# A change to a kernel

A Trainium2 kernel in raw Bass. Each change is traced through the code before it is run; then its result is given, and at the end why.

## The inputs

From the reference program:

~~~python
D_MODEL = 1024
BATCH = 1
SEQ = 256
DEPTH = 1
DEC_BATCH = 8
DEC_SEQ = 4
PAST_LEN = 1024
PAGE_SIZE = 128
MIX_W = D_MODEL
POOL_W = MIX_W // 2
POOL_WINDOWS = (2, 4, 8, 16)
N_POOL_GROUPS = 4
POOL_GW = POOL_W // N_POOL_GROUPS
POOL_STATE = 15
ATT_W = MIX_W - POOL_W
HEAD_DIM = 128
N_HEADS = ATT_W // HEAD_DIM
IDX_HEADS = 8
IDX_DIM = 64
TOPK_MAX = 256
ROPE_THETA = 10000.0
Q_BLOCK = 128
N_KEYS = 128
N_EXPERTS = N_KEYS * N_KEYS
PEER_HEADS = 8
PEER_TOPK = 16
PEER_QDIM = 256
PEER_HALF = PEER_QDIM // 2
PEER_BLOCK = 128
EPS = 1e-6
SPLIT_SIZES = (POOL_W, N_HEADS * HEAD_DIM, HEAD_DIM, HEAD_DIM, IDX_HEADS * IDX_DIM, IDX_DIM, IDX_HEADS)
IN_W = POOL_W + N_HEADS * HEAD_DIM + 2 * HEAD_DIM + IDX_HEADS * IDX_DIM + IDX_DIM + IDX_HEADS
kernel_name = "hybrid_pool_dsa_peer_step"
_drawn_inputs = setup_inputs
def setup_inputs(seed: int = 0) -> dict:
    key = jax.random.key(seed)
    ks = jax.random.split(key, 24)
    f32 = jnp.float32
    n_pages = PAST_LEN // PAGE_SIZE
    n_used = DEC_BATCH * n_pages
    n_pool = (n_used * 5 + 3) // 4
    nrm = lambda k, shape, s: jax.random.normal(k, shape, f32) * s
    perm = jax.random.permutation(ks[0], n_pool)[:n_used]
    return {
        "x_prompt": nrm(ks[1], (BATCH, SEQ, D_MODEL), 1.0),
        "x_sample": nrm(ks[2], (DEC_BATCH, DEC_SEQ, D_MODEL), 1.0),
        "cache_k": nrm(ks[3], (DEPTH, n_pool, PAGE_SIZE, HEAD_DIM), 1.0),
        "cache_v": nrm(ks[4], (DEPTH, n_pool, PAGE_SIZE, HEAD_DIM), 1.0),
        "cache_ik": nrm(ks[5], (DEPTH, n_pool, PAGE_SIZE, IDX_DIM), 1.0),
        "state_pool": nrm(ks[6], (DEPTH, DEC_BATCH, POOL_STATE, POOL_W), 1.0),
        "page_table": perm.reshape(DEC_BATCH, n_pages).astype(jnp.int32),
        "norm1_g": 1.0 + nrm(ks[7], (DEPTH, D_MODEL), 0.02),
        "w_in": nrm(ks[8], (DEPTH, D_MODEL, IN_W), D_MODEL ** -0.5),
        "q_norm_g": 1.0 + nrm(ks[9], (DEPTH, HEAD_DIM), 0.02),
        "k_norm_g": 1.0 + nrm(ks[10], (DEPTH, HEAD_DIM), 0.02),
        "w_pool": nrm(ks[11], (DEPTH, N_POOL_GROUPS, POOL_GW, POOL_GW), POOL_GW ** -0.5),
        "pool_scale": 1.0 + nrm(ks[12], (DEPTH, POOL_W), 0.1),
        "w_o": nrm(ks[13], (DEPTH, MIX_W, D_MODEL), MIX_W ** -0.5),
        "norm2_g": 1.0 + nrm(ks[14], (DEPTH, D_MODEL), 0.02),
        "w_pq": nrm(ks[15], (DEPTH, D_MODEL, PEER_HEADS * PEER_QDIM), D_MODEL ** -0.5),
        "sub_keys": nrm(ks[16], (DEPTH, PEER_HEADS, 2, N_KEYS, PEER_HALF), PEER_HALF ** -0.5),
        "expert_u": nrm(ks[17], (DEPTH, N_EXPERTS, D_MODEL), D_MODEL ** -0.5),
        "expert_v": nrm(ks[18], (DEPTH, N_EXPERTS, D_MODEL), 0.35),
    }
def setup_inputs(seed=0):
    import zlib
    import numpy as np
    out = dict(_drawn_inputs(seed))
    spreads = {}
    factors = {'q_norm_g': 5.968, 'norm2_g': 2.8}
    for name, (base, spread) in spreads.items():
        noise = np.random.default_rng([zlib.crc32(name.encode()), seed]).standard_normal(out[name].shape)
        drawn = base * np.exp(spread * noise) if base else spread * noise
        out[name] = __import__('jax').numpy.asarray(drawn.astype(out[name].dtype))
    for name, factor in factors.items():
        out[name] = (out[name] * factor).astype(out[name].dtype)
    return out
~~~

## The kernel

This version passes the check below. Parts that the changes do not touch are left out, as marked.

~~~python
from contextlib import ExitStack
import numpy as np
import concourse.bass as bass
from concourse import mybir
ALU = mybir.AluOpType
ACT = mybir.ActivationFunctionType
AX = mybir.AxisListType.X
F32 = mybir.dt.float32
F32R = mybir.dt.float32r
BF16 = mybir.dt.bfloat16
I32 = mybir.dt.int32
U32 = mybir.dt.uint32
P = 128
# ... lines 14 to 17 left out
TAKEN = -3e38
WINDOWS = (2, 4, 8, 16)
def shape_constants(SEQ, DB, DS, PAST, NH, HD, IH, ID, NST):
    NT = SEQ + DB * DS
    pos = np.concatenate([np.arange(SEQ), np.tile(PAST + np.arange(DS), DB)]).astype(np.float32)
# ... lines 23 to 68 left out
def hybrid_kernel(nc, x_t, cache_kt, cache_v, cache_ikt, state_pool, page_table, gain_cols, head_gains,
# ... lines 70 to 73 left out
    DB, NPG = page_table.shape
    SEQ = k_prompt.shape[2]
    DS = k_sample.shape[2]
    D = x_t.shape[0] * x_t.shape[1]
    HD, PAGE = cache_kt.shape[2:]
    ID = cache_ikt.shape[2]
    NPOOL = cache_kt.shape[1]
    PAST = NPG * PAGE
    NST, PW = state_pool.shape[2:]
    NG = w_pool.shape[1]
    NH = (D - PW) // HD
# ... lines 85 to 87 left out
    ZQ = IN_W // 4
    IH = (IN_W - PW - NH * HD - 2 * HD - ID) // (ID + 1)
    TK = 16
    KC = D // P
    NS = DB * DS
    NT = SEQ + NS
    TILES = ((0, P), (P, P), (SEQ, NS))
    KEYS = PAST + DS
    KSEL_P = min(256, SEQ // 4)
    KSEL_S = min(256, KEYS // 4)
# ... lines 98 to 105 left out
    assert SEQ == 2 * P and NS == 32 and D == 8 * P and PAGE == P and HD == P and NK == P and NG == 4
    assert DS == 4 and DB == 8 and IH == 8 and ID == 64 and NH == 4 and RH == 8 and NPG == 8
    ctx = ExitStack()
    psum = ctx.enter_context(nc.psum_tensor("psum", [P, 8, BANK], F32))
# ... lines 110 to 118 left out
    def take(name, shape, dt=F32):
        n = (int(np.prod(shape[1:])) * (2 if dt == BF16 else 4) + 31) // 32 * 8
        t = at(name, cur[0], shape, dt)
        cur[0] += n
        return t
# ... lines 124 to 138 left out
    kT = take("kT", [P, DB, PAST])
    ikT = at("ikT", F0, [ID, DB, PAST])
# ... lines 141 to 175 left out
    q_hi_c = at("q_hi_c", W0, [P, 3, KC, P], F32R)
    prob_p = take("prob_p", [P, NH, SEQ])
    sr_s = at("sr_s", cur[0], [P, 4, NK])
    h_rows = at("h_rows", cur[0], [NS, D])
# ... lines 180 to 196 left out
    cur[0] = F0 + NK * NT
    hT = at("hT", cur[0], [P, KC, NT])
    cat_lo = at("cat_lo", cur[0], [P, KC, SEQ], F32R)
    cat_p = at("cat_p", cur[0], [P, NG, SEQ])
    cur[0] += KC * NT
    sq = at("sq", cur[0], [P, KC, NT])
    log_s = at("log_s", cur[0], [P, 2, KEYS])
    QK = PAST // 4
    QW = QK + 1
    SEL = cur[0]
    score4 = at("score4", D0 + NG * NT, [P, QW])
    above4 = at("above4", D0, [P, QW])
    equal4 = at("equal4", D0 + 264, [P, QW])
    rank4 = at("rank4", D0 + 528, [P, QK])
    rel_s = take("rel_s", [P, 2, 4, QW])
    work4 = at("work4", SEL, [P, QW])
    sorted4 = at("sorted4", SEL + 264, [P, QK])
    other2 = at("other2", SEL + 520, [2 * NS, QK])
    pairs2 = [at(f"pairs2_{i}", SEL + 776 + 256 * i, [2 * NS, QK]) for i in range(2)]
    cur[0] += 8
    q_hi_ab = take("q_hi_ab", [P, 2, KC, P], F32R)
    qkT = take("qkT", [P, NH + 1, NT])
# ... lines 219 to 224 stand in the diff
    iq_s = take("iq_s", [64, DB, IH, DS])
    q_ring = at("q_ring", cur[0], [P, 2, SEQ])
    fold = take("fold", [P, 2, P])
    fold_iw = take("fold_iw", [NS, 2, P])
    pnewT = take("pnewT", [NS, 2, P])
    rstd_a = take("rstd_a", [P, NT])
    rstd_b = take("rstd_b", [P, NT])
    ik_new = take("ik_new", [64, NS])
    w_fold = take("w_fold", [P, 2, NS])
    pnew = take("pnew", [P, 2, NS])
    assert cur[0] <= F0 + NK * NT + 10 * D
    cur[0] = F0 + NK * NT + 10 * D
    rope_tmp = take("rope_tmp", [P, 4, (NH + 1) * HD // 2])
    head_sq = take("head_sq", [P, NH + 1, HD])
    idx_tmp = take("idx_tmp", [P, 4, (IH + 1) * ID // 2])
    gain5 = take("gain5", [P, NH + 1, HD])
    rope = take("rope", [P, 3, HD + ID])
    cat_s = at("cat_s", F0 + NK * NT + 10 * D + 4352, [P, KC, NS])
    iota = take("iota", [P, P])
    assert cur[0] <= F0 + NK * NT + 10 * D + 2 * KC * NT
    cur[0] = F0 + NK * NT + 10 * D + 2 * KC * NT
    pages = take("pages", [1, DB * NPG], I32)
# ... lines 247 to 249 left out
    ones = take("ones", [P, P])
# ... lines 251 to 272 left out
    raw_more = at("raw_more", cur[0] + 2 * D, [P, 2, KC, P])
    lo_more = at("lo_more", cur[0] + 2 * D, [P, 2, KC, P], F32R)
    i_pair = at("i_pair", cur[0], [P, 2, NB, 2, NU], F32R)
    rows_in = take("rows_in", [P, 2, D])
    w_high = at("w_high", cur[0] + D, [P, SEQ], F32R)
    w_ratio = at("w_ratio", cur[0] + D + SEQ, [P, SEQ])
    w_floor = at("w_floor", cur[0] + D + 2 * SEQ, [P, SEQ])
    cur[0] += 2 * D
# ... lines 281 to 288 left out
    H0 = cur[0]
    h_split = take("h_split", [P, KC, 2, SEQ], F32R)
    u_low = take("u_low", [P, 2, SEQ])
    cur[0] = H0
    x_res = take("x_res", [P, KC, NT])
    h_wide = take("h_wide", [P, D])
    y_acc = take("y_acc", [P, D])
    y_out = at("y_out", F0, [P, 2, D])
    assert cur[0] <= H0 + 2 * KC * SEQ + 2 * SEQ
    fab_ps = psum[:, 0, P:P + 2 * RH * TK].rearrange("p (c n) -> p c n", c=2)
    iota_ps = psum[:, 0, 0:P]
    top_ps = psum[:, 0, 3 * P:3 * P + 3 * RH].rearrange("p (t h) -> p t h", t=3)
    sum_ps = psum[:, 0, 3 * P + 3 * RH:3 * P + 6 * RH].rearrange("p (t h) -> p t h", t=3)
    sib_ps = psum[:, 1, 0:RSLOTS * TK].rearrange("p (r a) -> p r a", a=TK)
    fab_int = psum[:, 1, RSLOTS * TK:RSLOTS * TK + 2 * RH * TK].bitcast(U32).rearrange("p (c n) -> p c n", c=2)
    x1_save = nc.dram_tensor("x1_save", [P, KC, NT], F32, kind="Internal").ap()
    h_save = nc.dram_tensor("h_save", [NS, D], F32, kind="Internal").ap()
    S = Named(nc, ctx)
    w_slice_in = [ctx.enter_context(nc.semaphore(f"w_slice_in{i}")) for i in range(SLICES)]
    row_in = [ctx.enter_context(nc.semaphore(f"row_in{i}")) for i in range(2)]
    v_more_in = [ctx.enter_context(nc.semaphore(f"v_more_in{i}")) for i in range(2)]
# ... lines 310 to 317 stand in the diff
        return q_hi_ab[:, q] if q < 2 else q_hi_c[:, (q - 2) % 3]
    def q_low(r):
        return q_lo[:, (KC + r) % SLICES]
    def bc(ap, axis, n):
        a = ap.unsqueeze(axis)
        shape = list(a.shape)
        shape[axis] = n
        return a.to_broadcast(shape)
    FRONT = 16
    SPAN = (P, SEQ)
    W_IK = (28, 16, 20)
    K_SP = 44
    V_SP = 24
    V_OVER = 3 * NPG
    K_POOL = DB * NPG - K_SP
    UNITS = ((0, 2), (0, 3), (0, 1), (1, 2), (1, 3), (1, 1), (0, 0), (1, 0))
    CHUNKS = (0, 2, 4, 6, 1, 3, 5, 7)
    EXP_AT = 32
    SLOT_BANKS = (7, 6, 1)
    SLOTS_AT = 44
    G_AT = 48
# ... lines 339 to 390 left out
    def rs_copy(act, copy, q4):
        act.wait_ge(S["rs_psum"], 4 * q4 + 4)
        for t in range(2):
            a = copy(sr[:, t, 4 * q4:4 * q4 + 4, :].rearrange("p a b -> p (a b)"), psum[:, 4 + t, :])
        a.then_inc(S["rs_copied"], 1)
    with nc.Block() as block:
        @block.sync
        def _(sp):
# ... lines 399 to 409 left out
            def load_slice(q):
                old = q - SLICES
                if old >= Q_SAMPLE:
                    sp.wait_ge(S["rq_s_psum"], (old - Q_SAMPLE) // 4 + 1)
                elif old >= Q_PQ:
                    sp.wait_ge(S["rq_psum"], old - Q_PQ + 1)
                elif old >= 4:
                    sp.wait_ge(S["wo_psum"], 2 * (old - 4) + 2)
                elif old >= 0:
                    sp.wait_ge(S["wo_half"], old + 1)
                src = w_o_half[q] if q < Q_PQ else w_pq_cols[(q - Q_PQ) % RSLOTS]
                sp.dma_start(w_slice[:, q % SLICES], src).then_inc(w_slice_in[q % SLICES], 16)
# ... lines 422 to 428 left out
            for q in range(0, EARLY):
                load_slice(q)
# ... lines 431 to 433 left out
            for q in range(EARLY, 4):
                load_slice(q)
            def v_loads(i, n):
                page_loads(sp, DB * NPG - V_SP + i, cache_v, v_cache[:].rearrange("p b n d -> p (b n d)"), HD,
                           S["v_in_sp"], n)
            k_loads(24, K_SP - 24)
            load_slice(4)
            sp.wait_ge(S["log_p_psum"], 2)
            v_loads(0, 4)
            for i in range(1, 4):
                load_slice(4 + i)
                v_loads(4 * i, 4)
            for q in range(8, 12):
                load_slice(q)
            v_loads(16, V_SP - 16)
            sp.wait_ge(S["zp_copied"], 8)
            sp.wait_ge(S["rope_done"], 3)
            sp.wait_ge(S["idx_rope_done"], 3)
            for outs, col, w in ((( k_prompt, k_sample), O_K, HD), ((v_prompt, v_sample), O_V, HD),
                                 ((ik_prompt, ik_sample), O_IK, ID)):
                for t, (t0, n) in enumerate(TILES):
# ... lines 455 to 465 stand in the diff
                sp.dma_start(w_o_sb[:, i].rearrange("p a k j -> p (a k) j"), w_o_half[i]).then_inc(S["w_o_in"], 16)
            for q in range(22, Q_SAMPLE):
                load_slice(q)
            def load_u(row, slot):
                sp.dma_start(w_raw[:, slot], expert_ut[bass.ds(row, 1)].rearrange("a p c j -> p (a c) j")
                             ).then_inc(w_in_ring[slot], 16)
            def load_v(v):
                r = v % V_RING
                if v >= V_RING:
                    sp.wait_ge(S["prod_done"], NU + v - V_RING + 1)
                elif r < RING:
# ... lines 477 to 484 stand in the diff
            for n in range(FRONT):
                sp.wait_ge(S["prod_done"], n + 1)
                load_u(n + RING, n % RING)
                if n % 4 == 1 and n < 12:
                    q = Q_SAMPLE + SLICES * (n // 4 + 1)
                    for i in range(SLICES):
                        load_slice(q + i)
                if n == 8:
                    sp.wait_ge(S["rows_copied"], 2)
                    sp.dma_start(h_save, h_rows[:]).then_inc(S["h_saved"], 16)
                if n == 11:
                    sp.dma_start(x1_save, xT[:]).then_inc(S["x1_saved"], 16)
            with sp.Fori(FRONT // RING + 1, G_AT // RING) as m:
                for s in range(RING):
                    sp.wait_ge(S["prod_done"], RING * m + (s - RING + 1))
                    load_u(RING * m + s, s)
            for n in range(G_AT, NU):
                sp.wait_ge(S["prod_done"], n - RING + 1)
                load_u(n, n % RING)
            for v in range(NU):
                load_v(v)
# ... lines 506 to 523 left out
        def _(pe):
# ... lines 525 to 527 left out
            def token_ssq():
                pe.wait_ge(S["ones_set"], 1)
                pe.wait_ge(S["sq_summed"], 1)
                for t in range(2):
                    pe.matmul(psum[:, 4, 4 * t:4 * t + 4], sq[:, 0, t * P:(t + 1) * P], ones[:, 0:4], start=True,
                              stop=True, skip_group_check=True)
                for j in range(4):
                    mm = pe.matmul(psum[32 * j:32 * j + 32, 4, 8:12], sq[:, 0, SEQ:NT], ones[:, 0:4], start=True,
# ... lines 536 to 565 left out
            def scores_s(g, q, keys, new, banks):
                for lo, w, bank in ((0, BANK, banks[0]), (BANK, BANK, banks[1]), (PAST, DS, banks[2])):
                    for j in range(4):
                        k = new(4 * g + j) if lo == PAST else keys(4 * g + j)[:, lo:lo + w]
# ... lines 570 to 574 left out
            pe.wait_ge(S["rstd_half"], 1)
# ... lines 576 to 746 left out
            for i in (3, 5, 6, 7):
# ... lines 748 to 750 left out
                mm = pe.matmul(psum[:, 0, 0:SEQ], ones[:, :], sq2[:, CHUNKS[i], 0:SEQ], start=(i == 3),
                               stop=(i == KC - 1))
            mm.then_inc(S["ssq_done"], 1)
            def sample_logits(g):
                pe.wait_ge(S["k_in"], 16 * K_SP)
                pe.wait_ge(S["k_in_pool"], 16 * K_POOL)
                scores_s(g, q_s, lambda b: kT[:, b, :], lambda b: qkT[:, NH, SEQ + b * DS:SEQ + (b + 1) * DS],
                         ((2, 3, 4), (6, 7, 5))[g]).then_inc(S["log_g_done"], 1)
# ... lines 759 to 779 left out
            def rq(r, first=0, last=KC):
                if first == 0:
                    q_ready(r)
                    pe.wait_ge(S["rq_copied"], r - 1)
                out = psum[:, r % 2, 0:SEQ]
                for k in range(first, last):
                    for a in range(2):
                        pe.matmul(out, q_high(r)[:, k, :], h_split[:, k, a], start=(k == 0 and a == 0), stop=False)
                    mm = pe.matmul(out, q_low(r)[:, k, :], h_split[:, k, 0], start=False, stop=(k == KC - 1))
                if last == KC:
                    mm.then_inc(S["rq_psum"], 1)
            def rs(r):
                pe.wait_ge(S["rq_copied"], r + 1)
                if r == 0:
                    pe.wait_ge(S["keys_in"], 16)
                    pe.wait_ge(S["log_s_copied"], 2)
                q4 = r // 4
                if r % 4 == 0 and r >= 4:
                    pe.wait_ge(S["rs_copied"], q4)
                for t in range(2):
                    mm = pe.matmul(psum[:, 4 + t, (r % 4) * NK:(r % 4 + 1) * NK], q_ring[:, r % 2, t * P:(t + 1) * P],
                                   keysT[:, r, :], start=True, stop=True)
# ... lines 802 to 808 stand in the diff
                    for c in range(4):
                        rows = slice(32 * c, 32 * c + 32)
                        mm = pe.matmul(psum[:, (2, 3, 6, 7)[c], w0:w0 + w], fold16[rows, g, :], bias4[rows, w0:w0 + w],
                                       start=True, stop=True, skip_group_check=True, tile_position=(32 * c, 0))
                mm.then_inc(S["spread_psum"], 1)
            def sample_probs(g):
                pe.wait_ge(S["pnew_ready"], g + 1)
                if g:
                    pe.wait_ge(S["sT_copied"], 1)
                for n in range(NPG):
                    tr(psum[:, 2 + n // 4, (n % 4) * P:(n % 4 + 1) * P], log_s[:, g, n * P:(n + 1) * P])
                tr(psum[0:NS, 6 + g, P:2 * P], pnew[:, g, :]).then_inc(S["sT_psum"], 1)
            def sample_values(g):
                pe.wait_ge(S["v_in"], 16 * (DB * NPG - V_SP))
                pe.wait_ge(S["v_in_sp"], 16 * V_SP)
                pe.wait_ge(S["sT_copied"], g + 1)
                for n in range(-1, NPG):
                    for j in range(4):
                        rows = slice(32 * j, 32 * j + 32)
                        a, b = ((pnewT[:, g, rows], z[0:NS, 2, O_V:O_V + HD]) if n < 0 else
                                ((probT_s, probT)[g][:, n, rows], v_cache[:, 4 * g + j, n, :]))
                        mm = pe.matmul(psum[rows, 6 + g, 0:HD], a, b, start=(n < 0), stop=(n == NPG - 1),
                                       tile_position=(0, 32 * j), skip_group_check=True)
                mm.then_inc(S["ys_psum"], 1)
            def sample_heads():
                for g in range(2):
                    pe.wait_ge(S["ys_copied"], g + 1)
                    tr(psum[:, 2 + g, 0:P], ys_rows[:, g, :]).then_inc(S["ys_psum"], 1)
            def sample_wo():
                pe.wait_ge(S["w_o_in"], 16 * KC)
                pe.wait_ge(S["ys_copied"], 4)
                for k in range(KC):
                    for j in range(4):
                        mm = pe.matmul(psum[32 * j:32 * j + 32, 6, 0:2 * P], cat_s[:, k, :],
                                       w_o_sb[:, 4 * (k // 4) + j, :, k % 4, :], start=(k == 0), stop=(k == KC - 1),
                                       tile_position=(0, 32 * j), skip_group_check=True)
                mm.then_inc(S["wo_s_psum"], 1)
            def sample_wo_t():
                pe.wait_ge(S["wo_rows_copied"], 1)
                for a in range(2):
                    mm = tr(psum[:, 7, a * P:(a + 1) * P], wo_rows[:, a, :])
# ... lines 850 to 856 stand in the diff
            rq_first()
# ... lines 858 to 897 stand in the diff
                    pe.wait_ge(S["h2_s_ready"], 1)
                for j in range(4):
                    slice_in(KC + RSLOTS + 4 * i + j)
                if i:
                    pe.wait_ge(S["rq_s_copied"], i)
                for k in range(KC):
                    for j in range(4):
                        mm = pe.matmul(psum[32 * j:32 * j + 32, 6, 0:P], h2[:, k, SEQ:NT], w_slice[:, j, k, :],
                                       start=(k == 0), stop=(k == KC - 1), tile_position=(0, 32 * j),
                                       skip_group_check=True)
                mm.then_inc(S["rq_s_psum"], 1)
            def rq_s_t(i):
                pe.wait_ge(S["rq_s_copied"], i + 1)
                if i:
                    pe.wait_ge(S["q_tr_copied"], i)
                tr(psum[:, 7, 0:P], q_rows[:, i % 2, :]).then_inc(S["q_tr_psum"], 1)
            def rs_s():
                pe.wait_ge(S["q_tr_copied"], 4)
                for j in range(4):
                    for i in range(4):
                        mm = pe.matmul(psum[32 * i:32 * i + 32, 0, j * NK:(j + 1) * NK],
# ... lines 919 to 1042 left out
        def _(act):
            def copy(out, in_):
                return act.activation(out, in_, ACT.Copy)
# ... lines 1046 to 1048 left out
            act.wait_ge(S["rstd_half"], 1)
            act.activation(rstd_a[:, 0:12], rstd_b[:, 0:12], ACT.Sqrt).then_inc(S["rstd_root"], 1)
# ... lines 1051 to 1137 left out
                     psum[:, 2 + lo:4, :].rearrange("p a b -> p (a b)")).then_inc(S["pT_copied"], 1)
            def copy_yb(t):
                act.wait_ge(S["yb_psum"], t + 1)
                copy(cat_hi_a[:, :, t * P:(t + 1) * P], psum[:, t, :].rearrange("p (h t) -> p h t", h=NH)
                     ).then_inc(S["yb_copied"], 1)
            for g in range(NG):
                act.wait_ge(S["pool_psum"], NG + g + 1)
                pooled, gain = psum[:, 4 + (g + 1) % 4, :], gains[:, 2 * KC + g:2 * KC + g + 1]
                act.activation(cat_hi_p[:, g, :], pooled[:, 0:SEQ], ACT.Copy, scale=gain)
                act.activation(cat_p[:, g, :], pooled[:, 0:SEQ], ACT.Copy, scale=gain)
                act.activation(cat_s[:, g, :], pooled[:, SEQ:NT], ACT.Copy, scale=gain).then_inc(S["pool_copied"], 1)
            high_o(2)
            prompt_exp(0)
            high_o(3)
            copy_pT(0)
            prompt_exp(1)
            high_o(4)
            copy_pT(1)
            copy_yb(0)
            high_o(5)
            copy_yb(1)
            high_o(6)
# ... lines 1160 to 1166 stand in the diff
                act.wait_ge(S["x1_prompt"], i + 1)
                act.activation(sq2[:, c, 0:SEQ], xT[:, c, 0:SEQ], ACT.Square).then_inc(S["sq2_ready"], 1)
                if i in (3, 5):
                    high_q(i // 2 - 1)
# ... lines 1171 to 1182 stand in the diff
                    act.wait_ge(S["prod_done"], n - 3)
                copy(w_hi[:, s], w_raw[:, s]).then_inc(S["w_hi_ready"], 1)
            def copy_q(r):
                act.wait_ge(S["rq_psum"], r + 1)
                if r >= 2:
                    act.wait_ge(S["rs_psum"], r - 1)
                copy(q_ring[:, r % 2, :], psum[:, r % 2, 0:SEQ]).then_inc(S["rq_copied"], 1)
            def sample_exp(g):
                act.wait_ge(S["s_max"], g + 1)
                act.activation(log_s[:, g, :], log_s[:, g, :], ACT.Exp, bias=small[:, 42 + g:43 + g], scale=SC,
                               accum_out=small[:, 44 + g:45 + g]).then_inc(S["s_exp"], 1)
            def copy_sT(g):
                act.wait_ge(S["sT_psum"], g + 1)
                copy((probT_s, probT)[g][:].rearrange("p a b -> p (a b)"),
                     psum[:, 2:4, :].rearrange("p a b -> p (a b)"))
                copy(pnewT[:, g, :], psum[0:NS, 6 + g, P:2 * P]).then_inc(S["sT_copied"], 1)
            for c in range(KC):
                act.wait_ge(S["h2_ready"], c + 1)
# ... lines 1201 to 1259 stand in the diff
                v_landed(act, v)
                act.wait_ge(S["prod_done"], NU + v - 3)
                copy(w_hi[:, v % RING], v_raw(v)).then_inc(S["w_hi_ready"], 1)
            def next_w(s, m, n, free=True):
                split_w((s + 3) % RING, m + (1 if s == 0 else 2), n + 3, free)
            def ahead(m, s, free=True):
                n = RING * m + s
                act.wait_ge(S["prod_done"], n + 1)
                act.activation(store[:, bass.ds(n, 1)].rearrange("p a t -> p (a t)"), psum[:, 2 + s, 0:SEQ], ACT.Gelu
                               ).then_inc(S["act_free"], 1)
                next_w(s, m, n, free)
            def hot_i(k):
                act.wait_ge(S["i_high_ready"], k + 1)
                for b in range(NB):
                    t = NB * k + b
                    a = act.activation(i_pair[:, k % 2, b, 1, :], i_pair[:, k % 2, b, 0, :].bitcast(F32), ACT.Copy,
                                       scale=w_ratio[:, t:t + 1])
                a.then_inc(S["i_low_ready"], 1)
            def weighing(k):
                n, s = G_AT + k, k % RING
                done = weighed(k)
                act.wait_ge(S["prod_done"], n + 1)
# ... lines 1282 to 1377 left out
        def _(pool):
            steps = [0]
            def settle(ins):
                steps[0] += 1
                ins.then_inc(S["pool_step"], 1)
                pool.wait_ge(S["pool_step"], steps[0])
            pool.memset(ones[:, :], 1.0).then_inc(S["ones_set"], 1)
# ... lines 1385 to 1448 left out
            def low_q(r):
                pool.wait_ge(S["q_hi_ready"], KC + r + 1)
                pool.tensor_tensor(q_low(r), w_slice[:, (KC + r) % SLICES], q_high(r).bitcast(F32), ALU.subtract
                                   ).then_inc(S["q_lo_pool"], 1)
# ... lines 1453 to 1461 left out
            for r in range(Q_FIRST):
                low_q(r)
# ... lines 1464 to 1500 left out
        def _(dve):
            steps = [0]
            def settle(ins):
                steps[0] += 1
                ins.then_inc(S["dve_step"], 1)
                dve.wait_ge(S["dve_step"], steps[0])
            def inverse_mean(out, in_, n, half):
                settle(dve.tensor_scalar(out, in_, 1.0 / n, EPS, ALU.mult, ALU.add))
                dve.reciprocal(out, out).then_inc(half, 1)
            dve.wait_ge(S["gains_in"], 16 * len(gain_loads))
            for c in range(KC):
# ... lines 1512 to 1514 left out
                if c % 2 == 1:
                    dve.wait_ge(S["sq_ready"], c + 1)
                    ins = dve.tensor_tensor(sq[:, c - 1, :], sq[:, c - 1, :], sq[:, c, :], ALU.add)
            settle(ins)
            for c in (0, 4):
                ins = dve.tensor_tensor(sq[:, c, :], sq[:, c, :], sq[:, c + 2, :], ALU.add)
            settle(ins)
            dve.tensor_tensor(sq[:, 0, :], sq[:, 0, :], sq[:, 4, :], ALU.add).then_inc(S["sq_summed"], 1)
            dve.wait_ge(S["ssq_done"], 1)
            inverse_mean(rstd_b[:, 0:12], psum[:, 4, 0:12], D, S["rstd_half"])
            def rope_qk(i):
# ... lines 1526 to 1534 left out
                inverse_mean(small[0:n, 8:8 + NH + 1], small[0:n, 0:NH + 1], HD, S["head_var"])
# ... lines 1536 to 1556 left out
            for j in range(4):
                rows = slice(32 * j, 32 * j + 32)
                ins = dve.tensor_scalar(z[0:NS, 2, ZQ * j:ZQ * (j + 1)], psum[rows, 0, 0:ZQ], rstd_a[rows, 8:9], None,
                                        ALU.mult)
            ins.then_inc(S["z_s_copied"], 1)
# ... lines 1562 to 1604 left out
            def norm2_p(_):
                dve.wait_ge(S["ssq_done"], 2)
                inverse_mean(rstd_b[:, 0:SEQ], psum[:, 0, 0:SEQ], D, S["rstd_half"])
# ... lines 1608 to 1620 left out
            every = ones[:, 0:1].to_broadcast([P, QK])
# ... lines 1622 to 1630 left out
            def join(_):
                dve.tensor_copy(other2[quads[0], :], sorted4[quads[1], :])
                settle(dve.tensor_copy(other2[quads[1], :], sorted4[quads[3], :]))
                settle(dve.tensor_copy(sorted4[quads[1], :], sorted4[quads[2], :]))
                settle(dve.tensor_tensor(pairs2[0][:, :], first2, other2[:, ::-1], ALU.max))
            def order(stage):
                a, b = (pairs2[(stage + i) % 2][:, :].rearrange("p (n h d) -> p n h d", h=2, d=QK >> (stage + 1))
                        for i in range(2))
                dve.tensor_tensor(b[:, :, 0], a[:, :, 0], a[:, :, 1], ALU.max)
                settle(dve.tensor_tensor(b[:, :, 1], a[:, :, 0], a[:, :, 1], ALU.min))
            def cut(_):
                ends = pairs2[STAGES % 2]
# ... lines 1643 to 1645 left out
                for q in quads:
                    ins = dve.tensor_copy(limit4[q, :], most)
                ins.then_inc(S["limit_ready"], 1)
                dve.wait_ge(S["limit_ready"], 1)
            def tally(_):
# ... lines 1651 to 1657 left out
                for c, q in enumerate(quads):
                    ins = dve.tensor_copy(tallies[:, :, c], counts4[q, :])
                settle(ins)
                dve.tensor_tensor_scan(rank4[:, :], equal4[:, 0:QK], equal4[:, 0:QK], 0.0, ALU.add, ALU.max)
                settle(dve.tensor_reduce(spare, tallies[:, 0, :], AX, ALU.add))
            def admit(_):
# ... lines 1664 to 1668 left out
                for c, q in enumerate(quads):
                    ins = dve.tensor_copy(room4[q, :], room[:, :, c])
                settle(ins)
# ... lines 1672 to 1676 left out
            STAGES = 8
            assert QK == 1 << STAGES and ROUNDS * 8 == KSEL_S == QK
            rounds(6)
            rope_qk(2)
            rounds(5)
            select_p(0)
            rounds(3)
            select_p(1)
            norm_p(0)
            rounds(2)
            max_p(1)
            rounds(2)
            norm_p(1)
            def low_yb(t):
                dve.wait_ge(S["yb_copied"], t + 1)
                cols = slice(t * P, (t + 1) * P)
                dve.tensor_tensor(cat_lo[:, NG:NG + NH, cols], psum[:, t, :].rearrange("p (h t) -> p h t", h=NH),
                                  cat_hi_a[:, :, cols].bitcast(F32), ALU.subtract).then_inc(S["cat_lo_a"], 1)
            rounds(4)
            low_yb(0)
            rounds(4)
            low_yb(1)
            rounds(2)
            add_wo(0)
            for i in range(1, KC):
                add_wo(i)
# ... lines 1703 to 1711 stand in the diff
                dve.wait_ge(S["h_hi_p"], c + 2)
                dve.tensor_tensor(h_split[:, c:c + 2, 1, :], h2[:, c:c + 2, 0:SEQ],
                                  h_split[:, c:c + 2, 0, :].bitcast(F32), ALU.subtract).then_inc(S["h_lo_p"], 1)
            def low_q(r):
# ... lines 1716 to 1736 stand in the diff
                settle(dve.tensor_reduce(small[:, 40 + g:41 + g], log_s[:, g, :], AX, ALU.max))
                dve.tensor_scalar(small[:, 42 + g:43 + g], small[:, 40 + g:41 + g], -SC, None, ALU.mult
                                  ).then_inc(S["s_max"], 1)
            def norm_s(g):
                dve.wait_ge(S["s_exp"], g + 1)
                settle(dve.reciprocal(small[:, 46 + g:47 + g], small[:, 44 + g:45 + g]))
# ... lines 1743 to 1757 stand in the diff
            dve.wait_ge(S["wo_sT_psum"], 1)
            x_s = xT[:, :, SEQ:NT].rearrange("p (b a g) t -> p a b g t", a=2, g=2)
            for a in range(2):
                ins = dve.tensor_tensor(x_s[:, a], x_s[:, a], psum[:, 7, a * P:(a + 1) * P].rearrange(
                    "p (g b t) -> p b g t", g=2, b=2), ALU.add)
            ins.then_inc(S["x1_ready"], 1)
            dve.wait_ge(S["sq2_ready"], KC + 1)
# ... lines 1765 to 1771 stand in the diff
                              ).then_inc(S["h2_s_ready"], 1)
            def best16(tiles, values, places, left, sources):
                items = [(t, i) for t in tiles for i in range(len(sources[t]))]
                for t, i in items:
                    ins = dve.max(values[t][i][:, 0:8], sources[t][i])
                settle(ins)
                for t, i in items:
                    dve.max_index(places[t][i][:, 0:8], values[t][i][:, 0:8], sources[t][i])
                    ins = dve.match_replace(left[t][i], values[t][i][:, 0:8], sources[t][i], TAKEN)
                settle(ins)
                for t, i in items:
                    ins = dve.max(values[t][i][:, 8:16], left[t][i])
                settle(ins)
                for t, i in items:
                    ins = dve.max_index(places[t][i][:, 8:16], values[t][i][:, 8:16], left[t][i])
                settle(ins)
            def route(tiles, h0, blocks):
                four, two = range(2 * h0, 2 * h0 + 4), (h0, h0 + 1)
                slot = {t: i for i, t in enumerate(tiles)}
                best16(tiles, {t: [sv[:, t, r] for r in four] for t in tiles},
                       {t: [si[:, t, r] for r in four] for t in tiles},
                       {t: [rwork[:, slot[t], i] for i in range(4)] for t in tiles}, blocks)
                for t in tiles:
                    for i, h in enumerate(two):
                        ins = dve.tensor_tensor(cand[:, slot[t], i], bc(sv[:, t, 2 * h], 2, TK),
                                                bc(sv[:, t, 2 * h + 1], 1, TK), ALU.add)
                settle(ins)
# ... lines 1799 to 1856 left out
            def hots(k):
                if k >= 2:
                    dve.wait_ge(S["g_psum"], k - 1)
                for b in range(NB):
                    t = NB * k + b
                    ins = dve.tensor_scalar(i_pair[:, k % 2, b, 0, :], iota_ps, iT[:, t:t + 1], wT[:, t:t + 1],
                                            ALU.is_equal, ALU.mult)
                ins.then_inc(S["i_high_ready"], 1)
# ... lines 1865 to 1886 left out
                dve.tensor_tensor(g[:, 0:n], g[:, 0:n], low[:, 0:n], ALU.add).then_inc(S["dve_step"], 1)
# ... lines 1888 to 1896 left out
            def sum_row(u):
                dve.wait_ge(row_in[u % 2], 16 * (NS // 2 + u // 2 + 1))
                if u == 0:
                    dve.wait_ge(S["a_s_ready"], 1)
                    settle(dve.tensor_tensor(a_s[:, :], a_s[:, :], g_s[:, :], ALU.mult))
                    ins = dve.tensor_scalar(y_acc[:, :], rows_in[:, 0, :], a_s[:, 0:1], None, ALU.mult)
                else:
                    dve.wait_ge(S["rows_summed"], u)
                    ins = dve.scalar_tensor_tensor(y_acc[:, :], rows_in[:, u % 2, :], a_s[:, u:u + 1], y_acc[:, :],
                                                   ALU.mult, ALU.add)
                ins.then_inc(S["rows_summed"], 1)
# ... lines 1908 to 1960 left out
def kernel(**inputs):
# ... lines 1962 to 1965 left out
    SEQ, D = inputs["x_prompt"].shape[1:]
    DB, DS, _ = inputs["x_sample"].shape
    _, _, PAGE, HD = inputs["cache_k"].shape
    ID = inputs["cache_ik"].shape[3]
    NST, PW = a["state_pool"].shape[2:]
    NH = (D - PW) // HD
    IH = (inputs["w_in"].shape[2] - PW - NH * HD - 2 * HD - ID) // (ID + 1)
    PAST = a["page_table"].shape[1] * PAGE
    KC = D // P
# ... lines 1975 to 1978 left out
    x = np.concatenate([inputs["x_prompt"].reshape(SEQ, D), inputs["x_sample"].reshape(DB * DS, D)])
# ... lines 1980 to 1995 left out
    a.update(shape_constants(SEQ, DB, DS, PAST, (D - PW) // HD, HD, IH, ID, NST))
    outs = [("y_p", (2, P, D)), ("y_s", (P, D // P, DB * DS)),
# ... lines 1998 to 2005 left out
    y = np.ascontiguousarray(r.results[0]["y_p"]).reshape(1, SEQ, D)
    y_s = np.ascontiguousarray(r.results[0]["y_s"].transpose(2, 1, 0)).reshape(DB, DS, D)
    return (y, y_s) + tuple(r.results[0][n] for n, _ in outs[2:])
~~~

## The check

Each version is built for the chip and then run in the instruction-level simulator with its race detector on. The run must end, and the outputs must be finite and agree with the reference within bounds. A version can fail by a data race, a semaphore race, a deadlock, NaN or inf, wrong values, a read of memory that it has not written, or a refusal by the build. The simulator fills memory that was never written with NaN and refuses most reads of bytes that still belong to an earlier tile.

## Change 1, to the kernel above

~~~diff
--- before.py
+++ after.py
@@ -219,6 +219,7 @@
     fold16 = take("fold16", [P, 2, P], BF16)
     bias4 = take("bias4", [P, QW], BF16)
     mark4 = take("mark4", [P, 16])
+    few_s = take("few_s", [P, 2, DS])
     assert cur[0] <= F0 + NK * NT + 8 * D
     cur[0] = F0 + NK * NT + 8 * D
     q_s = take("q_s", [P, DB, 8, DS])
@@ -310,8 +311,8 @@
     w_in_ring = [ctx.enter_context(nc.semaphore(f"w_in_ring{i}")) for i in range(RING)]
     Q_FIRST = 3
     def q_high(r):
-        if r >= 13:
-            return q_hi_c[:, r - 13]
+        if r >= 14:
+            return q_hi_c[:, r - 14]
         i = r % 3 if r < 9 else (r - 9) % 2
         return q_hi_x[:] if i == 2 else q_hi_ab[:, i]
     def o_high(q):
@@ -455,11 +456,11 @@
                     dst = outs[0][0, 0, t0:t0 + n, :] if t < 2 else outs[1][0].rearrange("b s d -> (b s) d")
                     sp.dma_start(dst, z[0:n, t, col:col + w]).then_inc(S["rows_out"], 16)
             sp.dma_start(pool_prompt[0, 0], z[P - NST:P, 1, 0:PW]).then_inc(S["rows_out"], 16)
+            for q in range(12, 14):
+                load_slice(q)
             for b in range(DB):
                 sp.dma_start(pool_sample[0, b, NST - DS:NST, :], z[b * DS:(b + 1) * DS, 2, 0:PW]
                              ).then_inc(S["rows_out"], 16)
-            for q in range(12, 14):
-                load_slice(q)
             sp.wait_ge(S["log_g_done"], 2)
             for i in range(8):
                 load_slice(14 + i)
@@ -477,8 +478,9 @@
                     sp.wait_ge(S["prod_done"], NU - RING + v + 1)
                 sp.dma_start(v_raw(v).rearrange("p c j -> p (c j)"), v_rows[v]
                              ).then_inc(w_in_ring[r] if r < RING else v_more_in[r - RING], 16)
-            sp.wait_ge(S["wo_s_psum"], 1)
             for s in range(RING):
+                if s == 2:
+                    sp.wait_ge(S["sT_psum"], 2)
                 load_u(s, s)
             for q in range(Q_SAMPLE, Q_SAMPLE + SLICES):
                 load_slice(q)
@@ -802,7 +804,7 @@
                 mm.then_inc(S["rs_psum"], 1)
             def sample_spread(g):
                 pe.wait_ge(S["bias_s_ready"], 1)
-                pe.wait_ge(S["log_s_copied"], 2)
+                pe.wait_ge(S["log_s_copied"], 4)
                 if g:
                     pe.wait_ge(S["s_max"], 1)
                 for w0, w in ((0, QK), (QK, 1)):
@@ -850,7 +852,7 @@
                 mm.then_inc(S["wo_sT_psum"], 1)
             def sample_ssq():
                 pe.wait_ge(S["sq_summed"], 2)
-                pe.matmul(psum[:, 2, 0:NS], ones[:, :], rstd_b[:, SEQ:NT], start=True, stop=True
+                pe.matmul(psum[:, 7, SEQ:NT], ones[:, :], rstd_b[:, SEQ:NT], start=True, stop=True
                           ).then_inc(S["ssq_done"], 1)
             sample_logits(0)
             sample_logits(1)
@@ -858,40 +860,38 @@
             rq(2)
             rs(0)
             rs(1)
-            for r in range(3, 5):
+            for r in range(3, 7):
                 rq(r)
                 rs(r - 1)
             sample_spread(0)
-            for r in range(5, 7):
+            for r in range(7, 9):
                 rq(r)
                 rs(r - 1)
             sample_spread(1)
-            for r in range(7, 10):
+            for r in range(9, 11):
                 rq(r)
                 rs(r - 1)
             sample_probs(0)
-            rq(10, 0, 4)
+            rq(11, 0, 4)
             sample_probs(1)
-            rq(10, 4)
-            rs(9)
-            rq(11)
+            rq(11, 4)
             rs(10)
+            rq(12)
+            rs(11)
             sample_values(0)
             sample_values(1)
-            rq(12)
-            rs(11)
+            rq(13)
+            rs(12)
             sample_heads()
-            rq(13, 0, 2)
+            rq(14, 0, 2)
             sample_wo()
-            rq(13, 2, 4)
+            rq(14, 2, 4)
             sample_wo_t()
-            rq(13, 4)
-            rs(12)
-            rq(14)
+            rq(14, 4)
             rs(13)
-            sample_ssq()
             rq(15)
             rs(14)
+            sample_ssq()
             rs(15)
             def rq_s(i):
                 if i == 0:
@@ -1160,7 +1160,7 @@
             high_o(7)
             def high_q(r):
                 act.wait_ge(w_slice_in[(KC + r) % SLICES], 16 * ((KC + r) // SLICES + 1))
-                if 3 <= r < 13:
+                if 3 <= r < 14:
                     act.wait_ge(S["rq_psum"], r - 1 if r >= 11 else r - 2)
                 copy(q_high(r), w_slice[:, (KC + r) % SLICES]).then_inc(S["q_hi_ready"], 1)
             for i, c in enumerate(CHUNKS):
@@ -1171,12 +1171,14 @@
             high_q(2)
             act.wait_ge(S["rstd_half"], 2)
             act.activation(rstd_a[:, 0:SEQ], rstd_b[:, 0:SEQ], ACT.Sqrt).then_inc(S["rstd_root"], 1)
+            def copy_few(g):
+                act.wait_ge(S["log_g_done"], g + 1)
+                copy(few_s[:, g, :], psum[:, (4, 5)[g], 0:DS]).then_inc(S["log_s_copied"], 1)
             def copy_log(g):
-                act.wait_ge(S["log_g_done"], g + 1)
                 act.wait_ge(S["limit_ready"], 1)
-                big, few = ((2, 4), (6, 5))[g]
-                copy(log_s[:, g, 0:PAST], psum[:, big:big + 2, :].rearrange("p a b -> p (a b)"))
-                copy(log_s[:, g, PAST:KEYS], psum[:, few, 0:DS]).then_inc(S["log_s_copied"], 1)
+                big = (2, 6)[g]
+                copy(log_s[:, g, 0:PAST], psum[:, big:big + 2, :].rearrange("p a b -> p (a b)")
+                     ).then_inc(S["log_s_copied"], 1)
             def split_w(s, q, n, free=True):
                 act.wait_ge(w_in_ring[s], 16 * q)
                 if free:
@@ -1201,59 +1203,62 @@
                 copy(h_split[:, c, 0, :], h2[:, c, 0:SEQ]).then_inc(S["h_hi_p"], 1)
             copy_q(0)
             high_q(3)
+            copy_few(0)
+            copy_few(1)
             copy_q(1)
+            high_q(4)
+            copy_q(2)
             copy_log(0)
-            high_q(4)
+            high_q(5)
+            copy_q(3)
             copy_log(1)
-            for r in range(5, 7):
-                copy_q(r - 3)
-                high_q(r)
+            high_q(6)
+            copy_q(4)
             high_q(7)
-            copy_q(4)
             act.wait_ge(S["rows_out"], 16 * (9 + 1 + DB))
             rs_copy(act, copy, 0)
+            copy_q(5)
             high_q(8)
-            copy_q(5)
+            copy_q(6)
+            high_q(9)
             sample_exp(0)
-            high_q(9)
-            copy_q(6)
+            copy_q(7)
             high_q(10)
-            copy_q(7)
+            copy_q(8)
             sample_exp(1)
-            copy_q(8)
             rs_copy(act, copy, 1)
+            copy_q(9)
             high_q(11)
-            copy_q(9)
+            copy_q(10)
+            high_q(12)
             copy_sT(0)
             copy_sT(1)
-            high_q(12)
-            copy_q(10)
             copy_q(11)
+            high_q(13)
+            copy_q(12)
             for g in range(2):
                 act.wait_ge(S["ys_psum"], g + 1)
                 copy(ys_rows[:, g, :], psum[:, 6 + g, 0:HD]).then_inc(S["ys_copied"], 1)
-            high_q(13)
-            copy_q(12)
+            high_q(14)
+            rs_copy(act, copy, 2)
+            copy_q(13)
             for g in range(2):
                 act.wait_ge(S["ys_psum"], g + 3)
                 c0 = g * 4 * DS
                 copy(cat_s[:, NG:NG + NH, c0:c0 + 4 * DS].rearrange("p h (j s) -> p h j s", j=4),
                      psum[:, 2 + g, 0:P].rearrange("p (j h s) -> p h j s", j=4, s=DS)[:, 0:NH]
                      ).then_inc(S["ys_copied"], 1)
-            rs_copy(act, copy, 2)
-            high_q(14)
+            high_q(15)
             act.wait_ge(S["wo_s_psum"], 1)
             copy(wo_rows[:].rearrange("p a b -> p (a b)"), psum[:, 6, 0:2 * P]).then_inc(S["wo_rows_copied"], 1)
-            high_q(15)
+            copy_q(14)
+            split_w(0, 1, 0, False)
             act.wait_ge(S["x1_ready"], 1)
             act.activation(sq2[:, :, SEQ:NT], xT[:, :, SEQ:NT], ACT.Square).then_inc(S["sq2_ready"], 1)
-            copy_q(13)
-            copy_q(14)
-            split_w(0, 1, 0, False)
+            copy_q(15)
+            split_w(1, 1, 1, False)
             act.wait_ge(S["rstd_half"], 3)
             act.activation(rstd_a[:, SEQ:NT], rstd_b[:, SEQ:NT], ACT.Sqrt).then_inc(S["rstd_root"], 1)
-            copy_q(15)
-            split_w(1, 1, 1, False)
             rs_copy(act, copy, 3)
             split_w(2, 1, 2, False)
             def split_v(v):
@@ -1703,9 +1708,6 @@
                 if done[0] < ROUNDS and i < KC - 1:
                     rounds(1)
             assert done[0] == ROUNDS
-            join(0)
-            for stage in range(STAGES):
-                order(stage)
             norm2_p(0)
             h2_p(0)
             for c in range(0, KC, 2):
@@ -1716,21 +1718,29 @@
                 dve.wait_ge(S["q_hi_ready"], KC + r + 1)
                 dve.tensor_tensor(q_low(r), w_slice[:, (KC + r) % SLICES], q_high(r).bitcast(F32), ALU.subtract
                                   ).then_inc(S["q_lo_dve"], 1)
+            join(0)
+            order(0)
+            order(1)
+            low_q(3)
+            for stage in range(2, 5):
+                order(stage)
+            low_q(4)
+            for stage in range(5, STAGES):
+                order(stage)
             cut(0)
-            low_q(3)
+            low_q(5)
             tally(0)
-            low_q(4)
+            low_q(6)
             admit(0)
-            low_q(5)
-            low_q(6)
             def bar(g):
                 dve.wait_ge(S["spread_psum"], g + 1)
                 past = log_s[:, g, 0:PAST].rearrange("p (a k) -> p a k", k=QK)
                 new = log_s[:, g, PAST:KEYS].rearrange("p (a k) -> p a k", k=1)
+                few = few_s[:, g, :].rearrange("p (a k) -> p a k", k=1)
                 for i, bank in enumerate((2, 6)):
                     dve.tensor_tensor(past[:, 2 * i:2 * i + 2], past[:, 2 * i:2 * i + 2],
                                       psum[:, bank:bank + 2, 0:QK], ALU.add)
-                    ins = dve.tensor_tensor(new[:, 2 * i:2 * i + 2], new[:, 2 * i:2 * i + 2],
+                    ins = dve.tensor_tensor(new[:, 2 * i:2 * i + 2], few[:, 2 * i:2 * i + 2],
                                             psum[:, bank:bank + 2, QK:QW], ALU.add)
                 settle(ins)
             def max_s(g):
@@ -1743,15 +1753,15 @@
                 settle(dve.tensor_scalar(log_s[:, g, :], log_s[:, g, :], small[:, 46 + g:47 + g], None, ALU.mult))
                 dve.tensor_tensor(pnew[:, g, :].rearrange("p (b s) -> p b s", b=DB), bc(own[:, g, :], 2, DS),
                                   bc(log_s[:, g, PAST:KEYS], 1, DB), ALU.mult).then_inc(S["pnew_ready"], 1)
+            low_q(7)
             bar(0)
-            low_q(7)
             max_s(0)
             low_q(8)
             bar(1)
             low_q(9)
             max_s(1)
+            norm_s(0)
             low_q(10)
-            norm_s(0)
             norm_s(1)
             for r in range(11, RSLOTS):
                 low_q(r)
@@ -1765,7 +1775,7 @@
             dve.tensor_reduce(rstd_b[:, SEQ:NT], sq2[:, :, SEQ:NT].rearrange("p c t -> p t c"), AX, ALU.add
                               ).then_inc(S["sq_summed"], 1)
             dve.wait_ge(S["ssq_done"], 3)
-            inverse_mean(rstd_b[:, SEQ:NT], psum[:, 2, 0:NS], D, S["rstd_half"])
+            inverse_mean(rstd_b[:, SEQ:NT], psum[:, 7, SEQ:NT], D, S["rstd_half"])
             dve.wait_ge(S["rstd_root"], 3)
             settle(dve.tensor_tensor(h2[:, :, SEQ:NT], xT[:, :, SEQ:NT], bc(rstd_a[:, SEQ:NT], 1, KC), ALU.mult))
             dve.tensor_tensor(h2[:, :, SEQ:NT], h2[:, :, SEQ:NT], bc(gains[:, KC:2 * KC], 2, NS), ALU.mult
~~~

### Trace

**1. Hunks in order.**
- `few_s` [P,2,DS] is added after `mark4`.
- `q_high`: `q_hi_c` now serves r = 14, 15 (slots 0, 1). r = 13 moves to `q_hi_ab[:, 0]`.
- SP: slices 12 and 13 are loaded ahead of the eight `pool_sample` DMAs.
- SP: the `wo_s_psum` wait before `load_u` is gone. Slots 2 and 3 wait on `sT_psum` 2.
- PE: `sample_spread` waits `log_s_copied` 4. `sample_ssq` moves from bank 2 to bank 7, columns 256:288. The rq/rs sequence is re-interleaved.
- ACT: `high_q` guard widened to r < 14; `copy_few` split from `copy_log`; tail reordered.
- DVE: the sort moves behind `h2_p` and is interleaved with `low_q`; `bar` reads `few_s`; `norm_s(0)` and `low_q(10)` swap; `inverse_mean` reads bank 7.

**2. Does `few_s` fit?** Offsets in words from `F0 + NK*NT`: `KC*NT` 2304; `rel_s` 2056 gives 4360; +8 gives 4368; `q_hi_ab` 2048 gives 6416; `qkT` 1440 gives 7856; `fold16` 128 gives 7984; `bias4` 514 bytes padded to 136 words gives 8120, taking in the hunk's 7984 start; `mark4` 16 gives 8136; `few_s` 8 gives 8144. The limit is 8192 words, so 48 words (192 bytes) remain. The assert holds.

**3. Who writes and reads `few_s`?** ACT `copy_few(g)` waits `log_g_done` g+1 and copies banks 4 and 5, matching `((2, 3, 4), (6, 7, 5))[g]`. DVE reads it in `bar` after `spread_psum`, which PE raises only after `log_s_copied` 4. All four increments come from in-order ACT as few0, few1, log0, log1. So `rs(0)`'s wait for 2 still means banks 4 and 5 have been evacuated, and 4 means 2, 3, 6 and 7 are too. `bar` adds [P,2,1] operands with one PSUM input, which is legal by the Trainium skill's PSUM page. It writes `log_s[:, g, PAST:KEYS]` itself, so those columns are defined before `sample_exp`.

**4. Can `copy_log` overwrite live sort buffers?** `log_s` starts at `SEL`, as do `work4`, `sorted4`, `other2` and `pairs2`, up to SEL+1288. `copy_log` keeps `limit_ready`, raised in `cut` after all `order` stages. The DVE write at word 1024 of g=0 overlaps `pairs2[0]`, but DVE reaches it long after `cut`, with settles between. The early few copy no longer touches this area, which is why it may skip `limit_ready`.

**5. `q_high` slot reuse.** r=9 takes slot 0 (last r=6) and waits `rq_psum` 7. r=10 takes slot 1 (r=7), waits 8. r=11 takes slot 0 (r=9), waits 10. r=12 takes slot 1 (r=10), waits 11. r=13 takes slot 0 (r=11), waits 12, so rq(11) has finished. r=14 and 15 use `q_hi_c` with no guard; the earlier printed users there are the `o_high` slots, finished before the rq run. For `q_low`, r=14 reuses r=10's slot: slice 22 was loaded only after `rq_psum` 11. Does `split_w(0)` or `split_w(1)` hit `q_hi_c` if `w_hi` shares W0? The layout is not printed. `split_w(0)` follows `copy_q(14)` (rq(14) done) and `split_w(1)` follows `copy_q(15)`, so slot for slot it is covered.

**6. Deadlock, first trips.** ACT: q0, high 3, few0, few1, q1, high 4, q2, then `copy_log(0)`, which needs `cut`. DVE reaches `cut` through `low_q(3)` and `low_q(4)`, which need `high_q(3)` and `high_q(4)`; both precede `copy_log(0)`. `copy_q(2)` needs rq(2), whose low half is Pool's (`Q_FIRST` 3), and rs(0), which needs few0 and few1 but not the log copies. `low_q(5)` and `low_q(6)` come after `cut`, their highs after the log copies. No cycle.

**7. Middle trips.** rs(4) needs `rs_copied` 1; `rs_copy(0)` follows `copy_q(4)`, `high_q(7)` (rq(4) done) and `rows_out` 288. SP issues the last `rows_out` DMAs after `load_slice(13)`, which waits `rq_psum` 2; rq(0) and rq(1) show no dependence on `rows_out` in printed lines. `spread(0)` follows rs(5), so `copy_q(5)`. `sample_exp(0)` precedes `copy_q(7)`; DVE's `max_s(0)` needs `low_q(7)` and `spread(0)` only. rs(7) needs `copy_q(7)`, then `spread(1)`, `bar(1)`, `low_q(9)`, `max_s(1)`, with `high_q(9)` already issued. `sample_exp(1)` and then `rs_copy(1)` (rs(7) done) release rs(8).

**8. Late trips.** `probs(0)` overwrites banks 2, 3 and 6; `pnew_ready` 1 now follows `bar(1)` and `max_s(1)` in DVE order, settled. `low_q(10)` sits behind `norm_s(0)`, whose `s_exp` 1 is earlier on ACT. `probs(1)` needs `copy_sT(0)`, after `high_q(12)` (rq(10) done). rs(12) needs `rs_copied` 3; `rs_copy(2)` follows `high_q(14)` and needs rs(11), issued earlier. `copy_q(13)` follows it. `wo_t` lies inside rq(14), ahead of `copy_q(14)`, and `wo_rows_copied` precedes that copy on ACT.

**9. The tail.** `split_w(0)` waits `load_u(0)`, which needs only slice 23 (`rq_psum` 12). PE's `sample_ssq` sits after rs(14), which needs `copy_q(15)`; ACT does `sq2` first, then `copy_q(15)`, so `sq_summed` 2 arrives. `rstd_half` 3 follows `ssq_done` 3; `rs_copy(3)` needs rs(15), after ssq, already released. No ring of waits.

**10. Bank 7 for the sum.** Columns 256:288 fit 512. DVE's read of bank 7 for `x_s` precedes `x1_ready`, `sq2_ready` and `sq_summed`, hence the matmul. Next bank 7 writer printed is `rq_s_t(0)`, behind `rq_s(0)` and `h2_s_ready`, after DVE's read. No collision.

**11. The dropped `wo_s_psum` wait.** `load_u(0)` now starts after `rq_psum` 12. Since `sample_probs(1)` precedes the end of rq(11), and TensorE matmuls complete in program order per the Trainium skill's TensorE page, `sT_psum` 2 holds by then too. What `w_raw` overlays is in left-out lines. A gate on `sT_psum` at slot 2 would fit `w_raw` beginning at `hT`: slots 2 and 3 (words 2048 to 4096) then meet `log_s` at 2304, last read by those transposes, while slots 0 and 1 meet only `hT`, `cat_lo` and `cat_p`. This is an inference; `probT_s` or `w_o_sb` under slots 0 and 1 cannot be excluded.

**12. Correction and weighing.** Step 2 counted a stray eight words: 7984+136 is 8120, +16 is 8136, +8 is 8144, while `mark4` takes exactly 16 words, so the sum stands. No printed line shows a fault. The riskiest new access is the early `load_u(0)` and `load_u(1)`, ordered only by `load_slice(23)`'s wait `S["rq_psum"], old - Q_PQ + 1` = 12; second is `few_s`, closed by `pe.wait_ge(S["log_s_copied"], 4)`. The forecast is a pass, with the unseen overlay as the remaining doubt.

Verdict before the run: it passes the check (chance of passing: 79 in 100).

### Result

The version passed the check. It also gave the right result on a Trainium2 chip.

## Why change 1 passed

A near version failed with a data race:

~~~text
PsumBankConflict: PSUM bank conflict (core 0): PE WRITE(psum) and the earlier DVE READ(psum) both use PSUM bank 2, partitions 0-31, and nothing orders them: the earlier instruction is DVE instruction #277 and engine PE is only synchronized with DVE instructions through #276.
[cut]
~~~

From that version to this one:

~~~diff
--- before.py
+++ after.py
@@ -853,5 +853,5 @@
             def sample_ssq():
                 pe.wait_ge(S["sq_summed"], 2)
-                pe.matmul(psum[:, 2, 0:NS], ones[:, :], rstd_b[:, SEQ:NT], start=True, stop=True
+                pe.matmul(psum[:, 7, SEQ:NT], ones[:, :], rstd_b[:, SEQ:NT], start=True, stop=True
                           ).then_inc(S["ssq_done"], 1)
             sample_logits(0)
@@ -1776,5 +1776,5 @@
                               ).then_inc(S["sq_summed"], 1)
             dve.wait_ge(S["ssq_done"], 3)
-            inverse_mean(rstd_b[:, SEQ:NT], psum[:, 2, 0:NS], D, S["rstd_half"])
+            inverse_mean(rstd_b[:, SEQ:NT], psum[:, 7, SEQ:NT], D, S["rstd_half"])
             dve.wait_ge(S["rstd_root"], 3)
             settle(dve.tensor_tensor(h2[:, :, SEQ:NT], xT[:, :, SEQ:NT], bc(rstd_a[:, SEQ:NT], 1, KC), ALU.mult))
~~~

The weak place is the DVE read of the sample sum, `inverse_mean(rstd_b[:, SEQ:NT], ...)`. PE may not reuse that bank until the read is over.

In the parent, ACT ran `copy_q(15)` after `act.wait_ge(S["rstd_half"], 3)`, and `rs(15)` waits `rq_copied` 16. PE's later bank 2 writes therefore followed the read. This change moves `copy_q(15)` and `split_w(1)` ahead of that wait, where `split_w(0)` already stood, so nothing on this path carries DVE's progress to PE.

The near version kept the sum in bank 2. `sq_summed` 2 orders PE after every DVE instruction up to the `tensor_reduce`, likely #276. Read #277 is then likely the first instruction of `inverse_mean`. The PE write is likely the first expert matmul, since ACT reads `psum[:, 2 + s, 0:SEQ]` for those units; PE's loop is left out.

Bank 7, `psum[:, 7, SEQ:NT]`, holds because DVE's earlier read of it precedes `sq_summed` 2, and the next printed writer, `rq_s_t(0)`, stands behind `rq_s(0)` and `pe.wait_ge(S["h2_s_ready"], 1)`, which DVE raises after the read.

The deciding rule, two engines on one bank and quadrant must be ordered, comes from the message and the Trainium skill's PSUM page.

The trace in hindsight. Step 10 decided it: it orders bank 7 both before and after the sum. It did not ask why the sum left bank 2, so the ordering lost with `copy_q(15)` went unnamed.

Step 9 is false: "rs(14), which needs `copy_q(15)`". `rs` waits `rq_copied` r + 1, so rs(14) needs 15, that is `copy_q(14)`; rs(15) needs `copy_q(15)`.

Step 6 is false in one clause: "their highs after the log copies". ACT runs `high_q(5)` after `copy_log(0)` but before `copy_log(1)`; only `high_q(6)` follows both. The absence of a cycle does not depend on it.

Step 12 is false: "Step 2 counted a stray eight words". Step 2's 7984, 8120, 8136, 8144 recount correctly.

Step 11 guessed at the `w_raw` overlay and step 5 at `w_hi`; both rest on left-out lines. The pass settles those doubts for the simulator, and the chip gave the right result.

To carry over. When a copy on one engine moves ahead of a wait, check whether that copy's semaphore also told a third engine that a PSUM read was over, and find what now orders the bank's next writer.
